# A change to a kernel

A Trainium2 kernel in Tile. Each change is traced through the code before it is run; then its result is given, and at the end why.

## The inputs

From the reference program:

~~~python
D_MODEL = 1024
BATCH = 1
SEQ = 1024
DEPTH = 1
GRID_W = 64
CTX_LEN = 256
N_Q_HEADS = 8
N_KV_HEADS = 2
HEAD_DIM = 64
GROUP = N_Q_HEADS // N_KV_HEADS
ATTN_DIM = N_Q_HEADS * HEAD_DIM
KV_DIM = N_KV_HEADS * HEAD_DIM
CONV_DIM = D_MODEL - ATTN_DIM
MIX_DIM = ATTN_DIM + CONV_DIM
CONV_K = 3
OFF_K = ATTN_DIM
OFF_V = OFF_K + KV_DIM
OFF_B = OFF_V + KV_DIM
OFF_C = OFF_B + CONV_DIM
OFF_U = OFF_C + CONV_DIM
MIX_IN_DIM = OFF_U + CONV_DIM
D_FF = 2816
N_MOD = 9
ROPE_THETA = 10000.0
Q_BLOCK = 128
ATTN_SCALE = HEAD_DIM ** -0.5
EPS = 1e-6
kernel_name = "hybrid_dit_attn_shortconv_macaron"
_drawn_inputs = setup_inputs
def setup_inputs(seed: int = 0) -> dict:
    key = jax.random.key(seed)
    ks = jax.random.split(key, 24)
    f32 = jnp.float32
    nrm = lambda k, shape, s: jax.random.normal(k, shape, f32) * s
    gain = lambda k, shape: 1.0 + 0.05 * jax.random.normal(k, shape, f32)
    return {
        "x": nrm(ks[0], (BATCH, SEQ, D_MODEL), 1.0),
        "c": nrm(ks[1], (BATCH, D_MODEL), 1.0),
        "ctx": nrm(ks[2], (BATCH, CTX_LEN, D_MODEL), 1.0),
        "c_ctx": nrm(ks[3], (D_MODEL,), 1.0),
        "w_ada": nrm(ks[4], (DEPTH, D_MODEL, N_MOD * D_MODEL), 0.5 * D_MODEL ** -0.5),
        "b_ada": nrm(ks[5], (DEPTH, N_MOD * D_MODEL), 0.02),
        "norm_ffn1": gain(ks[6], (DEPTH, D_MODEL)),
        "w_ffn1_in": nrm(ks[7], (DEPTH, D_MODEL, 2 * D_FF), D_MODEL ** -0.5),
        "w_ffn1_out": nrm(ks[8], (DEPTH, D_FF, D_MODEL), D_FF ** -0.5),
        "norm_mix": gain(ks[9], (DEPTH, D_MODEL)),
        "w_mix_in": nrm(ks[10], (DEPTH, D_MODEL, MIX_IN_DIM), D_MODEL ** -0.5),
        "q_norm": gain(ks[11], (DEPTH, HEAD_DIM)),
        "k_norm": gain(ks[12], (DEPTH, HEAD_DIM)),
        "conv_w": nrm(ks[13], (DEPTH, CONV_K, CONV_DIM), CONV_K ** -0.5),
        "attn_out_norm": gain(ks[14], (DEPTH, ATTN_DIM)),
        "conv_out_norm": gain(ks[15], (DEPTH, CONV_DIM)),
        "w_mix_out": nrm(ks[16], (DEPTH, MIX_DIM, D_MODEL), MIX_DIM ** -0.5),
        "norm_ffn2": gain(ks[17], (DEPTH, D_MODEL)),
        "w_ffn2_in": nrm(ks[18], (DEPTH, D_MODEL, 2 * D_FF), D_MODEL ** -0.5),
        "w_ffn2_out": nrm(ks[19], (DEPTH, D_FF, D_MODEL), D_FF ** -0.5),
        "final_norm": gain(ks[20], (D_MODEL,)),
    }
def setup_inputs(seed=0):
    import zlib
    import numpy as np
    out = dict(_drawn_inputs(seed))
    spreads = {}
    factors = {'ctx': 3.343,
     'norm_ffn1': 7.09,
     'norm_mix': 3.115,
     'q_norm': 8.0,
     'k_norm': 8.0,
     'attn_out_norm': 26.546,
     'conv_out_norm': 24.854,
     'norm_ffn2': 7.902}
    for name, (base, spread) in spreads.items():
        noise = np.random.default_rng([zlib.crc32(name.encode()), seed]).standard_normal(out[name].shape)
        drawn = base * np.exp(spread * noise) if base else spread * noise
        out[name] = __import__('jax').numpy.asarray(drawn.astype(out[name].dtype))
    for name, factor in factors.items():
        out[name] = (out[name] * factor).astype(out[name].dtype)
    return out
~~~

## The kernel

This version passes the check below.

~~~python
from contextlib import ExitStack
import concourse.bass as bass
from concourse import mybir
from concourse._compat import with_exitstack
F32 = mybir.dt.float32
F32R = mybir.dt.float32r
AF = mybir.ActivationFunctionType
ALU = mybir.AluOpType
AX = mybir.AxisListType
P = 128
D = 1024
KD = D // P
SEQ = 1024
CTX = 256
DFF = 2816
NF = DFF // P
HD = 64
EPS = 1e-6
SCALE = HD ** -0.5
NKEY = SEQ + CTX
NKT = NKEY // P
@with_exitstack
def layer_kernel(
    ctx: ExitStack,
    tc,
    x_d,
    c_d,
    ctx_d,
    cctx_d,
    wada_d,
    bada_d,
    nf1_d,
    wi1_d,
    wo1_d,
    nmix_d,
    wmi_d,
    qn_d,
    kn_d,
    conv_d,
    an_d,
    cn_d,
    wmo_d,
    nf2_d,
    wi2_d,
    wo2_d,
    fin_d,
    const_d,
    rope_d,
    out_d,
):
    nc = tc.nc
    pe, act, dve, sp = nc.tensor, nc.scalar, nc.vector, nc.sync
    base = ctx.enter_context(tc.tile_pool(name="base", bufs=1))
    wp = ctx.enter_context(tc.tile_pool(name="wp", bufs=1))
    tp = ctx.enter_context(tc.tile_pool(name="tp", bufs=1))
    def slot(tag, shape, dt, name):
        return base.tile(shape, dt, tag=tag, name=name)
    def t2(name, shape=None, dt=F32):
        return tp.tile(shape or [P, 512], dt, tag="t2", name=name, bufs=6)
    cst = base.tile([P, 148], F32, name="cst")
    sp.dma_start(cst, const_d)
    ident = cst[:, 0:128]
    ones1 = cst[:, 128:129]
    blk2 = cst[:, 130:132]
    epst = base.tile([P, 1], F32, name="epst")
    dve.memset(epst, EPS)
    oh = base.tile([P, 4, 4], F32R, name="oh")
    ohf = cst[:, 132:148].rearrange("p (a b) -> p a b", a=4)
    act.copy(oh, ohf)
    rows = tp.tile([P, P], F32, tag="t2", name="rows", bufs=6)
    crow = tp.tile([16, P], F32, tag="t2", name="crow", bufs=6)
    sp.dma_start(crow[0:8, :], c_d.rearrange("o (a b) -> (o a) b", b=P))
    sp.dma_start(crow[8:16, :], cctx_d.rearrange("(a b) -> a b", b=P))
    dve.memset(rows, 0.0)
    r0 = 0
    off = {}
    for nm, ap, n in (
        ("b", bada_d, 72), ("nf1", nf1_d, 8), ("nmix", nmix_d, 8), ("nf2", nf2_d, 8),
        ("fin", fin_d, 8), ("an", an_d, 4), ("cn", cn_d, 4),
    ):
        src = ap.rearrange("o (a b) -> (o a) b", b=P) if nm != "fin" else ap.rearrange("(a b) -> a b", b=P)
        sp.dma_start(rows[r0:r0 + n, :], src)
        off[nm] = r0
        r0 += n
    sp.dma_start(rows[r0:r0 + 12, :], conv_d.rearrange("t (a b) -> (t a) b", b=P))
    off["cw"] = r0
    r0 += 12
    for nm, ap in (("qn", qn_d), ("kn", kn_d)):
        sp.dma_start(rows[r0:r0 + 1, 0:64], ap)
        sp.dma_start(rows[r0:r0 + 1, 64:128], ap)
        off[nm] = r0
        r0 += 1
    cols = base.tile([P, P], F32, name="cols")
    cs = base.tile([P, 2, 8], F32, name="cs")
    mod = base.tile([P, 2, 9, 8], F32, name="mod")
    amod = base.tile([P, 2, 3, 8], F32, name="amod")
    qgain = base.tile([P, 1], F32, name="qgain")
    def col(nm, i=0, n=1):
        return cols[:, off[nm] + i:off[nm] + i + n]
    xs_d = [tc.dram_tile([P, KD, 512], F32, name=f"xs{b}") for b in range(2)]
    psum = ctx.enter_context(tc.tile_pool(name="ps", bufs=1, space=bass.MemoryType.PSUM))
    psbufs = {"in": 4, "o": 3, "m": 1}
    def ps(tag, shape, name):
        return psum.tile(shape, F32, tag=tag, name=name, bufs=psbufs[tag])
    pt0 = ps("m", [P, 16], "pt0")
    pe.transpose(pt0, crow[0:16, :], ident[0:16, 0:16])
    act.activation(cs.rearrange("p a b -> p (a b)"), pt0, AF.Silu)
    pt1 = ps("m", [P, P], "pt1")
    pe.transpose(pt1, rows, ident)
    dve.tensor_copy(cols, pt1)
    dve.tensor_scalar(qgain, col("qn"), SCALE, None, op0=ALU.mult)
    def raw(name):
        return wp.tile([P, 1024], F32, tag="raw", name=name, bufs=3)
    def finish_mod(j, ms):
        for m in ms:
            if m in (1, 4, 7):
                i = (1, 4, 7).index(m)
                nm = ("nf1", "nmix", "nf2")[i]
                dve.scalar_tensor_tensor(amod[:, j, i, :], mod[:, j, m, :], 1.0, col(nm, 0, 8),
                                         op0=ALU.add, op1=ALU.mult)
            if m in (2, 8):
                dve.tensor_scalar(mod[:, j, m, :], mod[:, j, m, :], 0.5, None, op0=ALU.mult)
    def ada_head_steps():
        pm = [ps("in", [2, 512], f"pm{i}") for i in range(4)]
        for k in range(KD):
            for m in range(2):
                w = raw("wa")
                sp.dma_start(w, wada_d[k * P:(k + 1) * P, m * D:(m + 1) * D])
                for hh in range(2):
                    pe.matmul(pm[2 * m + hh], cs[:, :, k], w[:, hh * 512:(hh + 1) * 512],
                              start=(k == 0), stop=(k == KD - 1))
            yield
        mrow = slot("A3", [2, 4, 512], F32, "mrow")
        for i in range(4):
            act.copy(mrow[:, i, :], pm[i])
        pc = ps("m", [P, 2, 8, 2], "pc")
        for m in range(2):
            for d in range(8):
                pe.transpose(pc[:, m, d, :], mrow[:, 2 * m + d // 4, (d % 4) * P:(d % 4 + 1) * P],
                             ident[0:2, 0:2])
        for j in range(2):
            dve.tensor_tensor(mod[:, j, 0:2, :], pc[:, :, :, j],
                              col("b", 0, 16).rearrange("p (m d) -> p m d", m=2), op=ALU.add)
            finish_mod(j, (0, 1))
        yield
    def ada_steps(pairs):
        n = len(pairs)
        acc = slot("A2", [P, n, 1024], F32, "acc")
        for m in sorted(set(m for _, m in pairs)):
            idx = [i for i, (_, mm) in enumerate(pairs) if mm == m]
            for k in range(KD):
                w = raw("wa")
                sp.dma_start(w, wada_d[k * P:(k + 1) * P, m * D:(m + 1) * D])
                for i in idx:
                    j = pairs[i][0]
                    if k == 0:
                        dve.tensor_scalar(acc[:, i, :], w, cs[:, j, k:k + 1], None, op0=ALU.mult)
                    else:
                        dve.scalar_tensor_tensor(acc[:, i, :], w, cs[:, j, k:k + 1], acc[:, i, :],
                                                 op0=ALU.mult, op1=ALU.add)
                yield
        rowt = slot("A3", [n, 2, 512], F32, "rowt")
        for hh in range(2):
            pr = ps("m", [n, 512], "pr")
            for i in range(n):
                hi = t2("ahi", dt=F32R)
                lo = t2("alo", dt=F32R)
                a = acc[:, i, hh * 512:(hh + 1) * 512]
                act.copy(hi, a)
                dve.tensor_tensor(lo, a, hi.bitcast(F32), op=ALU.subtract)
                pe.matmul(pr, oh[:, i, 0:n], hi, start=(i == 0), stop=False)
                pe.matmul(pr, oh[:, i, 0:n], lo, start=False, stop=(i == n - 1))
            act.copy(rowt[:, hh, :], pr)
            yield
        pc = ps("m", [P, 8, n], "pc2")
        for d in range(8):
            pe.transpose(pc[:, d, :], rowt[:, d // 4, (d % 4) * P:(d % 4 + 1) * P], ident[0:n, 0:n])
        for i, (j, m) in enumerate(pairs):
            dve.tensor_tensor(mod[:, j, m, :], pc[:, :, i], col("b", 8 * m, 8), op=ALU.add)
        for i, (j, m) in enumerate(pairs):
            finish_mod(j, (m,))
        yield
    class Blk:
        pass
    def mkblk(name, N, j, t0, xtags, htags):
        b = Blk()
        b.name, b.N, b.j, b.t0, b.htags = name, N, j, t0, htags
        if len(xtags) == 2:
            b.x = [slot(t, [P, 4, N], F32, f"x_{name}") for t in xtags]
        else:
            t = slot(xtags[0], [P, 8, N], F32, f"x_{name}")
            b.x = [t[:, 0:4, :], t[:, 4:8, :]]
        return b
    def xd(b, d):
        return b.x[d // 4][:, d % 4, :]
    def load_x(b, src):
        for t in range(b.N // P):
            xt = tp.tile([P, 1024], F32, tag="hh", name="xtok", bufs=2)
            sp.dma_start(xt, src[t * P:(t + 1) * P, :])
            for half in range(2):
                pt = ps("o", [P, 4, P], "ptx")
                for d in range(4):
                    pe.transpose(pt[:, d, :], xt[:, (half * 4 + d) * P:(half * 4 + d + 1) * P], ident)
                act.copy(b.x[half][:, :, t * P:(t + 1) * P], pt)
            yield
    def rstd_bcast(s, N, nfeat, name):
        nt = N // P
        ss = ps("m", [P, nt], "ss")
        for t in range(nt):
            pe.matmul(ss[:, t:t + 1], s[:, t * P:(t + 1) * P], ones1, start=True, stop=True)
        sd = tp.tile([P, nt], F32, tag="sd", name="sd", bufs=2)
        act.activation(sd, ss, AF.Sqrt, scale=1.0 / nfeat, bias=epst)
        rs = tp.tile([P, nt], F32, tag="rs", name="rs", bufs=2)
        dve.reciprocal(rs, sd)
        rb = ps("m", [P, N], "rb")
        for t in range(nt):
            pe.matmul(rb[:, t * P:(t + 1) * P], rs[:, t:t + 1].to_broadcast([P, P]), ident,
                      start=True, stop=True)
        r = tp.tile([P, N], F32, tag="rbs", name="rbs", bufs=1)
        act.copy(r, rb)
        return r
    def sumsq(chunks, N):
        s = t2("ssum", [P, N])
        act.activation(s, chunks[0], AF.Square)
        for ch in chunks[1:]:
            q = t2("sq", [P, N])
            act.activation(q, ch, AF.Square)
            dve.tensor_tensor(s, s, q, op=ALU.add)
        return s
    def split_h(b, dt_name):
        hi = slot(b.htags[0], [P, KD, b.N], F32R, f"h{b.name}h")
        lo = slot(b.htags[1], [P, KD, b.N], F32R, f"h{b.name}l")
        return hi, lo
    def norm_mod_steps(b, which):
        N = b.N
        s = t2("ssum", [P, N])
        act.activation(s, xd(b, 0), AF.Square)
        for d in range(1, KD):
            q = t2("sq", [P, N])
            act.activation(q, xd(b, d), AF.Square)
            dve.tensor_tensor(s, s, q, op=ALU.add)
            if d % 2 == 1:
                yield
        r = rstd_bcast(s, N, D, b.name)
        yield
        hi, lo = split_h(b, "h")
        sh = (0, 3, 6)[which]
        for d in range(KD):
            t = t2("nt", [P, N])
            dve.scalar_tensor_tensor(t, xd(b, d), amod[:, b.j, which, d:d + 1], r,
                                     op0=ALU.mult, op1=ALU.mult)
            bias = mod[:, b.j, sh, d:d + 1]
            act.activation(hi[:, d, :], t, AF.Identity, bias=bias)
            dve.scalar_tensor_tensor(lo[:, d, :], t, bias, hi[:, d, :].bitcast(F32),
                                     op0=ALU.add, op1=ALU.subtract)
            if d % 2 == 1:
                yield
        b.h = (hi, lo)
        yield
    def norm_mod(b, which):
        for _ in norm_mod_steps(b, which):
            pass
    def wunit(src, shape3, name):
        r = raw("wr")
        rv = r.rearrange("p (a b) -> p a b", a=shape3) if shape3 else r
        sp.dma_start(rv, src)
        w = wp.tile([P, 2, 1024], F32R, tag="wu", name=name, bufs=5)
        act.copy(w[:, 0, :], r)
        dve.tensor_tensor(w[:, 1, :], r, w[:, 0, :].bitcast(F32), op=ALU.subtract)
        return w
    def wcols(w_d, c0, name):
        return wunit(w_d[:, c0:c0 + P].rearrange("(k p) c -> p k c", p=P), KD, name)
    def wrows(w_d, r0, name):
        return wunit(w_d[r0:r0 + P, :], None, name)
    def proj(pt, w, b):
        hi, lo = b.h
        for k in range(KD):
            wh = w[:, 0, k * P:(k + 1) * P]
            wl = w[:, 1, k * P:(k + 1) * P]
            pe.matmul(pt, wh, hi[:, k, :], start=(k == 0), stop=False)
            pe.matmul(pt, wh, lo[:, k, :], start=False, stop=False)
            pe.matmul(pt, wl, hi[:, k, :], start=False, stop=(k == KD - 1))
    class FFN:
        def __init__(self, blocks, wi, wo, gm):
            self.blocks, self.wi, self.wo, self.gm = blocks, wi, wo, gm
            self.T = sum(b.N for b in blocks)
            self.offs = {}
            o = 0
            for b in blocks:
                self.offs[b.name] = o
                o += b.N
            self.st = [dict() for _ in range(NF)]
        def load(self, f):
            st = self.st[f]
            if "g" not in st:
                st["g"] = wcols(self.wi, f * P, "wg")
                st["u"] = wcols(self.wi, DFF + f * P, "wu_")
        def load_o(self, f):
            self.st[f]["o"] = wrows(self.wo, f * P, "wo")
        def gate(self, f, b):
            st = self.st[f]
            if "hh" not in st:
                st["hh"] = tp.tile([P, 2, self.T], F32R, tag="hh", name="hh", bufs=2)
            st["pg" + b.name] = ps("in", [P, b.N], "pg")
            proj(st["pg" + b.name], st["g"], b)
        def up(self, f, b):
            st = self.st[f]
            pu = ps("in", [P, b.N], "pu")
            proj(pu, st["u"], b)
            hh, o = st["hh"], self.offs[b.name]
            sg = t2("sg", [P, b.N])
            act.activation(sg, st["pg" + b.name], AF.Silu)
            dve.tensor_tensor(sg, sg, pu, op=ALU.mult)
            act.copy(hh[:, 0, o:o + b.N], sg)
            dve.tensor_tensor(hh[:, 1, o:o + b.N], sg, hh[:, 0, o:o + b.N].bitcast(F32), op=ALU.subtract)
        def out(self, f, b, d, c0=0, n=None):
            st = self.st[f]
            n = n or b.N
            w, hh, o = st["o"], st["hh"], self.offs[b.name] + c0
            po = ps("o", [P, n], "po")
            wh = w[:, 0, d * P:(d + 1) * P]
            wl = w[:, 1, d * P:(d + 1) * P]
            pe.matmul(po, wh, hh[:, 0, o:o + n], start=True, stop=False)
            pe.matmul(po, wh, hh[:, 1, o:o + n], start=False, stop=False)
            pe.matmul(po, wl, hh[:, 0, o:o + n], start=False, stop=True)
            xv = xd(b, d)[:, c0:c0 + n]
            dve.scalar_tensor_tensor(xv, po, mod[:, b.j, self.gm, d:d + 1], xv, op0=ALU.mult, op1=ALU.add)
        def run(self, side=None, first_split=False, tail=None):
            blocks = self.blocks
            for f in range(NF):
                self.load(f)
                if f == 0 and first_split:
                    self.load(1)
                    for b in blocks:
                        for ff in range(2):
                            self.gate(ff, b)
                            self.up(ff, b)
                    groups = []
                elif f == 1 and first_split:
                    groups = []
                elif f == NF - 1 and tail is not None:
                    tail(f)
                    return
                else:
                    groups = [(k, b) for b in blocks for k in (self.gate, self.up)]
                chunks = [(b, d) for b in blocks for d in range(KD)] if f > 0 else []
                ng = max(len(groups), 1)
                per = -(-len(chunks) // ng)
                for i in range(ng):
                    if groups:
                        groups[i][0](f, groups[i][1])
                    for b, d in chunks[i * per:(i + 1) * per]:
                        self.out(f - 1, b, d)
                self.load_o(f)
                if side is not None:
                    side(f)
            for b in blocks:
                for d in range(KD):
                    self.out(NF - 1, b, d)
    def adv(gen, n=1):
        for _ in range(n):
            if next(gen, "end") == "end":
                return False
        return True
    L0 = mkblk("0", 512, 0, 0, ("X0a", "X0b"), ("A0", "A1"))
    L1 = mkblk("1", 512, 0, 512, ("X1a", "X1b"), ("A2", "A3"))
    CX = mkblk("c", 256, 1, 1024, ("XCa", "XCb"), ("HC0", "HC1"))
    gx0 = load_x(L0, x_d[0:512])
    gxc = load_x(CX, ctx_d)
    ga = ada_head_steps()
    for k in range(KD):
        adv(ga)
        if k < 4:
            adv(gx0)
    adv(gx0, 9)
    adv(ga, 9)
    norm_mod(L0, 0)
    adv(gxc, 9)
    norm_mod(CX, 0)
    gens = [
        ada_steps([(0, 2), (1, 2)]),
        load_x(L1, x_d[512:1024]),
        ada_steps([(0, 3), (0, 4), (1, 3), (1, 4)]),
        ada_steps([(0, 5), (0, 6), (0, 7), (0, 8)]),
    ]
    def side_a(f):
        n = 11 if f == 0 else 3
        for _ in range(n):
            while gens and not adv(gens[0]):
                gens.pop(0)
        if f == NF - 1:
            while gens:
                if not adv(gens[0]):
                    gens.pop(0)
            norm_mod(L1, 0)
    FFN([L0, CX], wi1_d, wo1_d, 2).run(side_a, first_split=True)
    kst_cc = []
    v_c = base.tile([P, 2, 2, P], F32R, name="v_c")
    def qk_raw(pt, N, gain, dst, ss):
        act.activation(dst, pt, AF.Identity, scale=gain)
        sq = t2("qsq", [P, N])
        act.activation(sq, pt, AF.Square)
        for t in range(N // P):
            pe.matmul(ss[:, t, :], sq[:, t * P:(t + 1) * P], blk2, start=True, stop=True)
    def qk_rs(ss, nt, name):
        n = nt * 2
        sd = tp.tile([P, 32], F32, tag="sd", name=name + "sd", bufs=2)
        act.activation(sd[:, 0:n], ss.rearrange("p a b -> p (a b)"), AF.Sqrt, scale=1.0 / HD, bias=epst)
        rs = tp.tile([P, 32], F32, tag="rs", name=name + "rs", bufs=2)
        dve.reciprocal(rs[:, 0:n], sd[:, 0:n])
        return rs[:, 0:n].rearrange("p (a b) -> p a b", b=2)
    def qk_scale(g, N, rs, tabs, dst):
        nt = N // P
        rx = t2("rx", [P, nt, 2, HD])
        dve.tensor_copy(rx, rs.unsqueeze(3).to_broadcast([P, nt, 2, HD]))
        rb = ps("o", [P, N], "qrb")
        for t in range(nt):
            pe.matmul(rb[:, t * P:(t + 1) * P], rx[:, t].rearrange("p a b -> p (a b)"), ident,
                      start=True, stop=True)
        if tabs is not None:
            ct, st = tabs
            sw = t2("qsw", [P, N])
            gp = g.rearrange("(a b) n -> a b n", b=2)
            wp_ = sw.rearrange("(a b) n -> a b n", b=2)
            sp.dma_start(wp_[:, 0, :], gp[:, 1, :])
            sp.dma_start(wp_[:, 1, :], gp[:, 0, :])
            dve.tensor_tensor(g, g, ct, op=ALU.mult)
            dve.tensor_tensor(sw, sw, st, op=ALU.mult)
            dve.tensor_tensor(g, g, sw, op=ALU.add)
        dve.tensor_tensor(dst, g, rb, op=ALU.mult)
    def expand_k(kf, kst, c0, N):
        for g in range(2):
            src = kf[g * HD:(g + 1) * HD, :]
            hi0 = kst[g][g * HD:(g + 1) * HD, 0, c0:c0 + N]
            for r in range(2):
                act.copy(kst[g][r * HD:(r + 1) * HD, 0, c0:c0 + N], src)
            for r in range(2):
                dve.tensor_tensor(kst[g][r * HD:(r + 1) * HD, 1, c0:c0 + N], src, hi0.bitcast(F32),
                                  op=ALU.subtract)
    def make_v(pt, N, vt, t0):
        vf = t2("vf", [P, N])
        act.copy(vf, pt)
        nt = N // P
        pv = ps("o", [P, nt, P], "pvt")
        for t in range(nt):
            pe.transpose(pv[:, t, :], vf[:, t * P:(t + 1) * P], ident)
        for g in range(2):
            src = pv[:, :, g * HD:(g + 1) * HD]
            hi = vt[:, t0:t0 + nt, g, 0:HD]
            act.copy(hi, src)
            dve.tensor_tensor(vt[:, t0:t0 + nt, g, HD:P], src, hi.bitcast(F32), op=ALU.subtract)
    def ctx_kv():
        kt_ = slot("XCb", [P, 2, 2, CTX], F32R, "kstc")
        kst_cc.extend([kt_[:, 0], kt_[:, 1]])
        kst_c = kst_cc
        w = wcols(wmi_d, 512, "wk")
        pt = ps("in", [P, CTX], "pk")
        proj(pt, w, CX)
        kf = t2("kfc", [P, CTX])
        ss = ps("m", [P, 2, 2], "kss")
        qk_raw(pt, CTX, col("kn"), kf, ss)
        qk_scale(kf, CTX, qk_rs(ss, 2, "kc"), None, kf)
        expand_k(kf, kst_c, 0, CTX)
        w = wcols(wmi_d, 640, "wv")
        pt = ps("in", [P, CTX], "pv")
        proj(pt, w, CX)
        make_v(pt, CTX, v_c, 0)
    def spill(b, i):
        for h in range(2):
            sp.dma_start(xs_d[i][:, 4 * h:4 * h + 4, :], b.x[h])
    gens_b = [norm_mod_steps(CX, 1), norm_mod_steps(L0, 1)]
    kv_done = []
    def side_b(f):
        if f >= 1:
            for _ in range(2):
                if gens_b and not adv(gens_b[0]):
                    gens_b.pop(0)
                    if len(gens_b) == 1:
                        ctx_kv()
                    else:
                        spill(L0, 0)
    FFN([L1], wi1_d, wo1_d, 2).run(side_b)
    assert not gens_b
    norm_mod(L1, 1)
    spill(L1, 1)
    cu = [slot(f"HC{i}", [P, 2, SEQ + 2], F32, f"cu{i}") for i in range(2)]
    for i in range(2):
        dve.memset(cu[i][:, :, 0:1], 0.0)
        dve.memset(cu[i][:, :, SEQ + 1:SEQ + 2], 0.0)
    sT = [None, None]
    def cu_proj(b, j):
        w = wcols(wmi_d, 1280 + j * P, "wc")
        pc = ps("in", [P, 512], "pcc")
        proj(pc, w, b)
        ct = t2("cgate")
        act.copy(ct, pc)
        w = wcols(wmi_d, 1792 + j * P, "wuu")
        pu = ps("in", [P, 512], "puu")
        proj(pu, w, b)
        dve.tensor_tensor(cu[j // 2][:, j % 2, 1 + b.t0:1 + b.t0 + 512], ct, pu, op=ALU.mult)
    def b_proj(b, j):
        w = wcols(wmi_d, 768 + j * P, "wb")
        pb = ps("in", [P, 512], "pbb")
        proj(pb, w, b)
        return pb
    def conv_do(i, j, dst):
        t0 = 512 * i
        z = cu[j // 2][:, j % 2, :]
        dve.tensor_scalar(dst, z[:, t0:t0 + 512], col("cw", j), None, op0=ALU.mult)
        dve.scalar_tensor_tensor(dst, z[:, t0 + 1:t0 + 513], col("cw", 4 + j), dst,
                                 op0=ALU.mult, op1=ALU.add)
        dve.scalar_tensor_tensor(dst, z[:, t0 + 2:t0 + 514], col("cw", 8 + j), dst,
                                 op0=ALU.mult, op1=ALU.add)
    tabs = {}
    def btabs(i):
        if i not in tabs:
            tabs[i] = slot("XCa", [P, 2, 512], F32, "tabs")
            sp.dma_start(tabs[i], rope_d[:, :, 512 * i:512 * i + 512])
        return tabs[i][:, 0, :], tabs[i][:, 1, :]
    def k_proj(b, i, dst):
        w = wcols(wmi_d, 512, "wk")
        pt = ps("in", [P, 512], "pk")
        proj(pt, w, b)
        ss = ps("m", [P, 4, 2], "kss")
        qk_raw(pt, 512, col("kn"), dst, ss)
        qk_scale(dst, 512, qk_rs(ss, 4, "k"), btabs(i), dst)
    def v_proj(b, i, vt):
        w = wcols(wmi_d, 640, "wv")
        pt = ps("in", [P, 512], "pv")
        proj(pt, w, b)
        make_v(pt, 512, vt, 4 * i)
    def q_proj(b, i, qf):
        ss = ps("m", [P, 16, 2], "qss")
        for t in range(4):
            w = wcols(wmi_d, t * P, "wq")
            pt = ps("in", [P, 512], "pq")
            proj(pt, w, b)
            qk_raw(pt, 512, qgain, qf[:, t, :], ss[:, 4 * t:4 * t + 4, :])
        return qk_rs(ss, 16, "q")
    def q_rope(i, qf, rs, t):
        qk_scale(qf[:, t, :], 512, rs[:, 4 * t:4 * t + 4, :], btabs(i), qf[:, t, :])
    def expand_q(qf, qst, t):
        e, o = qst[:, 2 * t, :], qst[:, 2 * t + 1, :]
        act.copy(e[0:64, :], qf[0:64, :])
        act.copy(o[64:128, :], qf[64:128, :])
        dve.tensor_tensor(e[64:128, :], qf[0:64, :], e[0:64, :].bitcast(F32), op=ALU.subtract)
        dve.tensor_tensor(o[0:64, :], qf[64:128, :], o[64:128, :].bitcast(F32), op=ALU.subtract)
    sT[0] = tp.tile([P, 4, 512], F32, tag="hh", name="sT0", bufs=2)
    for j in range(4):
        cu_proj(L0, j)
        act.copy(sT[0][:, j, :], b_proj(L0, j))
    q0 = slot("X0a", [P, 4, 512], F32, "q0")
    rs0 = q_proj(L0, 0, q0)
    k0 = slot("X1b", [P, 512], F32, "k0")
    v_l = slot("X1a", [P, 8, 2, P], F32R, "v_l")
    k_proj(L0, 0, k0)
    v_proj(L0, 0, v_l)
    qst = [slot(f"A{i}", [P, 8, 512], F32R, f"qst{i}") for i in range(2)]
    sT[1] = tp.tile([P, 4, 512], F32, tag="hh", name="sT1", bufs=2)
    for j in range(4):
        q_rope(0, q0, rs0, j)
        cu_proj(L1, j)
        expand_q(q0[:, j, :], qst[0], j)
        t = t2("cv")
        conv_do(0, j, t)
        dve.tensor_tensor(sT[0][:, j, :], sT[0][:, j, :], t, op=ALU.mult)
        conv_do(1, j, sT[1][:, j, :])
    q1 = slot("X0b", [P, 4, 512], F32, "q1")
    rs1 = q_proj(L1, 1, q1)
    k1 = t2("k1")
    k_proj(L1, 1, k1)
    kst = [slot(f"HC{g}", [P, 2, SEQ], F32R, f"kst{g}") for g in range(2)]
    expand_k(k0, kst, 0, 512)
    expand_k(k1, kst, 512, 512)
    v_proj(L1, 1, v_l)
    for j in range(4):
        pb = b_proj(L1, j)
        dve.tensor_tensor(sT[1][:, j, :], sT[1][:, j, :], pb, op=ALU.mult)
        if j < 3:
            q_rope(1, q1, rs1, j)
            expand_q(q1[:, j, :], qst[1], j)
    aT = [slot(f"X0{'ab'[i]}", [P, 4, 512], F32, f"aT{i}") for i in range(2)]
    KTS = ((0, 1, 2), (3, 4), (5, 6, 7), (8, 9))
    def soft(qt, g, h, pdst, rsum):
        i, qc = qt // 4, (qt % 4) * P
        q = qst[i][:, 4 * g + h, qc:qc + P]
        mx = tp.tile([P, 3], F32, tag="mx", name="mx", bufs=4)
        sp_ = []
        for c in range(3):
            n = 512 if c < 2 else CTX
            t = ps("in", [P, n], "s_")
            sp_.append(t)
            for r in range(2):
                ks = kst[g][:, r, c * 512:(c + 1) * 512] if c < 2 else kst_cc[g][:, r, :]
                pe.matmul(t, q, ks, start=(r == 0), stop=(r == 1))
            dve.tensor_reduce(mx[:, c:c + 1], t, axis=AX.X, op=ALU.max)
        nm = tp.tile([P, 1], F32, tag="nm", name="nm", bufs=4)
        dve.tensor_reduce(nm, mx, axis=AX.X, op=ALU.max, negate=True)
        for c in range(3):
            n = 512 if c < 2 else CTX
            act.activation(pdst[:, c * 512:c * 512 + n], sp_[c], AF.Exp, bias=nm,
                           accum_out=rsum[:, h, c:c + 1])
    def tp_t(ptiles, kt):
        pt = ps("o", [P, 4, P], "pT")
        for h in range(4):
            pe.transpose(pt[:, h, :], ptiles[h][:, kt * P:(kt + 1) * P], ident)
        hi = t2("pth", dt=F32R)
        lo = t2("ptl", dt=F32R)
        ptf = pt.rearrange("p a b -> p (a b)")
        act.copy(hi, ptf)
        dve.tensor_tensor(lo, ptf, hi.bitcast(F32), op=ALU.subtract)
        return hi, lo
    def tp_v(g, pv, kt, hl):
        v = v_l[:, kt, g, :] if kt < 8 else v_c[:, kt - 8, g, :]
        pe.matmul(pv, v, hl[0], start=(kt == 0), stop=False)
        pe.matmul(pv, v, hl[1], start=False, stop=(kt == NKT - 1))
    def attn_end(qt, g, pv, rsum):
        i, qc = qt // 4, (qt % 4) * P
        rt = tp.tile([P, 4], F32, tag="rt", name="rt", bufs=2)
        dve.tensor_reduce(rt, rsum, axis=AX.X, op=ALU.add)
        rr = tp.tile([P, 4], F32, tag="rr", name="rr", bufs=2)
        dve.reciprocal(rr, rt)
        rx = t2("rx", [P, 4, HD])
        act.copy(rx, rr.unsqueeze(2).to_broadcast([P, 4, HD]))
        rbp = ps("o", [P, 2, P], "rbp")
        for e in range(2):
            pe.matmul(rbp[:, e, :], rx[:, 2 * e:2 * e + 2].rearrange("p a b -> p (a b)"), ident,
                      start=True, stop=True)
        tm = t2("atm", [HD, 4, P])
        pvv = pv.rearrange("p (a b) -> p a b", a=4)
        act.copy(tm, pvv[HD:P])
        dst = aT[i][:, 2 * g:2 * g + 2, qc:qc + P]
        for e in range(2):
            dve.tensor_tensor(dst[e * HD:(e + 1) * HD], pvv[0:HD, e::2, :], tm[:, e::2, :], op=ALU.add)
        dve.tensor_tensor(dst, dst, rbp, op=ALU.mult)
    def back(prev, kts):
        qt, g, ptiles, rsum, st = prev
        if "pv" not in st:
            st["pv"] = ps("m", [P, 512], "pvo")
        for kt in kts:
            hl = tp_t(ptiles, kt)
            if "pend" in st:
                tp_v(g, st["pv"], *st["pend"])
            st["pend"] = (kt, hl)
        if kts[-1] == NKT - 1:
            tp_v(g, st["pv"], *st["pend"])
            attn_end(qt, g, st["pv"], rsum)
    prev = None
    for gi in range(16):
        qt, g = gi // 2, gi % 2
        big = slot(("A2", "A3")[gi % 2], [P, 3, 1280], F32, "pbig")
        sm = wp.tile([P, 1280], F32, tag="wu", name="psm", bufs=5)
        ptiles = [big[:, 0, :], big[:, 1, :], big[:, 2, :], sm]
        rsum = tp.tile([P, 4, 3], F32, tag="rsum", name="rsum", bufs=3)
        for h in range(4):
            soft(qt, g, h, ptiles[h], rsum)
            if gi == 0 and h == 0:
                q_rope(1, q1, rs1, 3)
                expand_q(q1[:, 3, :], qst[1], 3)
            if prev is not None:
                back(prev, KTS[h])
        prev = (qt, g, ptiles, rsum, {})
    for h in range(4):
        back(prev, KTS[h])
    def mix_norm(i, tags):
        hi = slot(tags[0], [P, KD, 512], F32R, f"mh{i}")
        lo = slot(tags[1], [P, KD, 512], F32R, f"ml{i}")
        for src, o, nm in ((aT[i], 0, "an"), (sT[i], 4, "cn")):
            s = sumsq([src[:, j, :] for j in range(4)], 512)
            r = rstd_bcast(s, 512, 512, "m")
            for j in range(4):
                t = t2("mt")
                dve.scalar_tensor_tensor(t, src[:, j, :], col(nm, j), r, op0=ALU.mult, op1=ALU.mult)
                act.copy(hi[:, o + j, :], t)
                dve.tensor_tensor(lo[:, o + j, :], t, hi[:, o + j, :].bitcast(F32), op=ALU.subtract)
        return hi, lo
    def reload(b, i, tags):
        b.x = [slot(t, [P, 4, 512], F32, f"x_{b.name}") for t in tags]
        for h in range(2):
            sp.dma_start(b.x[h], xs_d[i][:, 4 * h:4 * h + 4, :])
    def mix_out(b):
        for d in range(KD):
            w = wcols(wmo_d, d * P, "wmo")
            po = ps("o", [P, 512], "pmo")
            proj(po, w, b)
            dve.scalar_tensor_tensor(xd(b, d), po, mod[:, 0, 5, d:d + 1], xd(b, d),
                                     op0=ALU.mult, op1=ALU.add)
    reload(L0, 0, ("X1a", "X1b"))
    L0.h = mix_norm(0, ("A2", "A3"))
    L1.h = mix_norm(1, ("A0", "A1"))
    reload(L1, 1, ("X0a", "X0b"))
    F2 = FFN([L0, L1], wi2_d, wo2_d, 8)
    mix_out(L0)
    L0.htags = ("A2", "A3")
    L1.htags = ("A0", "A1")
    mix_out(L1)
    F2.load(0)
    norm_mod(L0, 2)
    norm_mod(L1, 2)
    dg = slot("XCa", [P, KD, P], F32, "dg")
    for d in range(KD):
        act.activation(dg[:, d, :], ident, AF.Copy, scale=col("fin", d))
    def final(b, c0, n):
        nt = n // P
        s = sumsq([xd(b, d)[:, c0:c0 + n] for d in range(KD)], n)
        ss = ps("m", [P, nt], "fss")
        for t in range(nt):
            pe.matmul(ss[:, t:t + 1], s[:, t * P:(t + 1) * P], ones1, start=True, stop=True)
        sd = tp.tile([P, nt], F32, tag="sd", name="fsd", bufs=2)
        act.activation(sd, ss, AF.Sqrt, scale=1.0 / D, bias=epst)
        rs = tp.tile([P, nt], F32, tag="rs", name="frs", bufs=2)
        dve.reciprocal(rs, sd)
        for t in range(nt):
            ot = wp.tile([P, 1024], F32, tag="wu", name="ot", bufs=5)
            c = c0 + t * P
            for half in range(2):
                pt = ps("in", [P, 4, P], "pto")
                for d in range(4):
                    pe.matmul(pt[:, d, :], b.x[half][:, d, c:c + P], dg[:, 4 * half + d, :],
                              start=True, stop=True)
                o = ot[:, half * 512:(half + 1) * 512]
                pf = pt.rearrange("p a b -> p (a b)")
                if half == 0:
                    act.activation(o, pf, AF.Copy, scale=rs[:, t:t + 1])
                else:
                    dve.tensor_scalar(o, pf, rs[:, t:t + 1], None, op0=ALU.mult)
            sp.dma_start(out_d[b.t0 + c:b.t0 + c + P, :], ot)
    def tail(f):
        F2.gate(f, L0)
        F2.up(f, L0)
        F2.load_o(f)
        for d in range(KD):
            F2.out(f - 1, L0, d)
        F2.gate(f, L1)
        for d in range(KD):
            F2.out(f, L0, d)
        F2.up(f, L1)
        final(L0, 0, 512)
        for d in range(KD):
            F2.out(f - 1, L1, d)
        for c0 in (0, 256):
            for d in range(KD):
                F2.out(f, L1, d, c0, 256)
            final(L1, c0, 256)
    F2.run(None, first_split=True, tail=tail)
_INS = ['x', 'c', 'ctx', 'c_ctx', 'w_ada', 'b_ada', 'norm_ffn1', 'w_ffn1_in', 'w_ffn1_out', 'norm_mix',
        'w_mix_in', 'q_norm', 'k_norm', 'conv_w', 'attn_out_norm', 'conv_out_norm', 'w_mix_out',
        'norm_ffn2', 'w_ffn2_in', 'w_ffn2_out', 'final_norm']
_SQUEEZE = {'x', 'ctx', 'w_ada', 'w_ffn1_in', 'w_ffn1_out', 'w_mix_in', 'conv_w', 'w_mix_out',
            'w_ffn2_in', 'w_ffn2_out'}
def _constants():
    import numpy as np
    cst = np.zeros((P, 148), np.float32)
    cst[:, 0:128] = np.eye(P, dtype=np.float32)
    cst[:, 128] = 1.0
    cst[0:64, 130] = 1.0
    cst[64:128, 131] = 1.0
    for i in range(4):
        cst[:, 132 + 4 * i + i] = 1.0
    n_freq = HD // 4
    inv = (np.float32(10000.0) ** (-np.arange(n_freq, dtype=np.float32) / np.float32(n_freq))).astype(np.float32)
    t = np.arange(SEQ)
    row = (t // 64).astype(np.float32)
    colu = (t % 64).astype(np.float32)
    ang = np.concatenate([row[:, None] * inv, colu[:, None] * inv], axis=-1)
    cos, sin = np.cos(ang), np.sin(ang)
    rope = np.zeros((P, 2, SEQ), np.float32)
    for p in range(P):
        i = (p % HD) // 2
        rope[p, 0] = cos[:, i]
        rope[p, 1] = sin[:, i] if p % 2 else -sin[:, i]
    return cst, rope
def _build(arrays):
    import numpy as np
    import concourse.bacc as bacc
    import concourse.tile as tile
    nc = bacc.Bacc("TRN2", target_bir_lowering=False, num_devices=1)
    args = [nc.dram_tensor(n, a.shape, mybir.dt.from_np(a.dtype), kind="ExternalInput").ap()
            for n, a in arrays.items()]
    out = nc.dram_tensor("out_0_dram", (SEQ, D), F32, kind="ExternalOutput").ap()
    with tile.TileContext(nc) as tc:
        layer_kernel(tc, *args, out)
    return nc
def _arrays(inputs):
    import numpy as np
    arrays = {}
    for name in _INS:
        a = np.ascontiguousarray(np.asarray(inputs[name]))
        if name in _SQUEEZE:
            a = a.reshape(a.shape[1:])
        arrays[f"in_{name}_dram"] = a
    cst, rope = _constants()
    arrays["in_const_dram"] = cst
    arrays["in_rope_dram"] = rope
    return arrays
def kernel(**inputs):
    from concourse.bass_utils import run_bass_kernel_spmd as run
    arrays = _arrays(inputs)
    nc = _build(arrays)
    r = run(nc, [arrays], core_ids=[0])
    return r.results[0]["out_0_dram"].reshape(1, SEQ, D)
~~~

## The check

Each version is built for the chip and then run in the instruction-level simulator with its race detector on. The run must end, and the outputs must be finite and agree with the reference within bounds. A version can fail by a data race, a semaphore race, a deadlock, NaN or inf, wrong values, a read of memory that it has not written, or a refusal by the build. The simulator fills memory that was never written with NaN and refuses most reads of bytes that still belong to an earlier tile. Tile gives a tile its slot at its first write; tiles of one tag take their slots in the order in which the code first writes them, while other ready work may be reordered; a deadlock over slots is found when the kernel is built.

## Change 1, to the kernel above

~~~diff
--- before.py
+++ after.py
@@ -573,13 +573,15 @@
     expand_k(k0, kst, 0, 512)
     expand_k(k1, kst, 512, 512)
     v_proj(L1, 1, v_l)
-    for j in range(4):
+    def b1(j):
         pb = b_proj(L1, j)
         dve.tensor_tensor(sT[1][:, j, :], sT[1][:, j, :], pb, op=ALU.mult)
-        if j < 3:
-            q_rope(1, q1, rs1, j)
-            expand_q(q1[:, j, :], qst[1], j)
-    aT = [slot(f"X0{'ab'[i]}", [P, 4, 512], F32, f"aT{i}") for i in range(2)]
+    def q1_rope(j):
+        q_rope(1, q1, rs1, j)
+        expand_q(q1[:, j, :], qst[1], j)
+    b1(0)
+    q1_rope(0)
+    aT = [None, None]
     KTS = ((0, 1, 2), (3, 4), (5, 6, 7), (8, 9))
     def soft(qt, g, h, pdst, rsum):
         i, qc = qt // 4, (qt % 4) * P
@@ -629,6 +631,8 @@
         tm = t2("atm", [HD, 4, P])
         pvv = pv.rearrange("p (a b) -> p a b", a=4)
         act.copy(tm, pvv[HD:P])
+        if aT[i] is None:
+            aT[i] = slot(("X0a", "X0b")[i], [P, 4, 512], F32, f"aT{i}")
         dst = aT[i][:, 2 * g:2 * g + 2, qc:qc + P]
         for e in range(2):
             dve.tensor_tensor(dst[e * HD:(e + 1) * HD], pvv[0:HD, e::2, :], tm[:, e::2, :], op=ALU.add)
@@ -645,27 +649,10 @@
         if kts[-1] == NKT - 1:
             tp_v(g, st["pv"], *st["pend"])
             attn_end(qt, g, st["pv"], rsum)
-    prev = None
-    for gi in range(16):
-        qt, g = gi // 2, gi % 2
-        big = slot(("A2", "A3")[gi % 2], [P, 3, 1280], F32, "pbig")
-        sm = wp.tile([P, 1280], F32, tag="wu", name="psm", bufs=5)
-        ptiles = [big[:, 0, :], big[:, 1, :], big[:, 2, :], sm]
-        rsum = tp.tile([P, 4, 3], F32, tag="rsum", name="rsum", bufs=3)
-        for h in range(4):
-            soft(qt, g, h, ptiles[h], rsum)
-            if gi == 0 and h == 0:
-                q_rope(1, q1, rs1, 3)
-                expand_q(q1[:, 3, :], qst[1], 3)
-            if prev is not None:
-                back(prev, KTS[h])
-        prev = (qt, g, ptiles, rsum, {})
-    for h in range(4):
-        back(prev, KTS[h])
     def mix_norm(i, tags):
         hi = slot(tags[0], [P, KD, 512], F32R, f"mh{i}")
         lo = slot(tags[1], [P, KD, 512], F32R, f"ml{i}")
-        for src, o, nm in ((aT[i], 0, "an"), (sT[i], 4, "cn")):
+        for src, o, nm in ((sT[i], 4, "cn"), (aT[i], 0, "an")):
             s = sumsq([src[:, j, :] for j in range(4)], 512)
             r = rstd_bcast(s, 512, 512, "m")
             for j in range(4):
@@ -678,24 +665,48 @@
         b.x = [slot(t, [P, 4, 512], F32, f"x_{b.name}") for t in tags]
         for h in range(2):
             sp.dma_start(b.x[h], xs_d[i][:, 4 * h:4 * h + 4, :])
-    def mix_out(b):
-        for d in range(KD):
-            w = wcols(wmo_d, d * P, "wmo")
-            po = ps("o", [P, 512], "pmo")
-            proj(po, w, b)
-            dve.scalar_tensor_tensor(xd(b, d), po, mod[:, 0, 5, d:d + 1], xd(b, d),
-                                     op0=ALU.mult, op1=ALU.add)
-    reload(L0, 0, ("X1a", "X1b"))
-    L0.h = mix_norm(0, ("A2", "A3"))
-    L1.h = mix_norm(1, ("A0", "A1"))
-    reload(L1, 1, ("X0a", "X0b"))
+    def mix_out(b, d):
+        w = wcols(wmo_d, d * P, "wmo")
+        po = ps("in", [P, 512], "pmo")
+        proj(po, w, b)
+        dve.scalar_tensor_tensor(xd(b, d), po, mod[:, 0, 5, d:d + 1], xd(b, d),
+                                 op0=ALU.mult, op1=ALU.add)
+    prev = None
+    for gi in range(16):
+        qt, g = gi // 2, gi % 2
+        sm = wp.tile([P, 1280], F32, tag="wu", name="psm", bufs=5)
+        if gi == 0:
+            ptiles = [slot("X0a", [P, 1280], F32, "p0"), slot("X1b", [P, 1280], F32, "p1"), sm,
+                      wp.tile([P, 1280], F32, tag="wu", name="psm", bufs=5)]
+        else:
+            big = slot(("A2", "A3")[gi % 2], [P, 3, 1280], F32, "pbig")
+            ptiles = [big[:, 0, :], big[:, 1, :], big[:, 2, :], sm]
+        rsum = tp.tile([P, 4, 3], F32, tag="rsum", name="rsum", bufs=3)
+        for h in range(4):
+            soft(qt, g, h, ptiles[h], rsum)
+            if gi == 0 and h < 3:
+                b1(h + 1)
+                q1_rope(h + 1)
+            if prev is not None:
+                back(prev, KTS[h])
+        prev = (qt, g, ptiles, rsum, {})
+    L0.h = mix_norm(0, ("A0", "A2"))
+    reload(L0, 0, ("X1b", "X0a"))
+    for h in range(4):
+        back(prev, KTS[h])
+        mix_out(L0, 2 * h)
+        mix_out(L0, 2 * h + 1)
+    L1.h = mix_norm(1, ("A1", "A3"))
+    reload(L1, 1, ("X1a", "X0b"))
     F2 = FFN([L0, L1], wi2_d, wo2_d, 8)
-    mix_out(L0)
-    L0.htags = ("A2", "A3")
-    L1.htags = ("A0", "A1")
-    mix_out(L1)
+    L0.htags = ("A0", "A2")
+    L1.htags = ("A1", "A3")
+    gn = norm_mod_steps(L0, 2)
+    for d in range(KD):
+        mix_out(L1, d)
+        adv(gn, 2)
     F2.load(0)
-    norm_mod(L0, 2)
+    adv(gn, 99)
     norm_mod(L1, 2)
     dg = slot("XCa", [P, KD, P], F32, "dg")
     for d in range(KD):
~~~

### Trace

1. The hunks in order.
 - Hunk 1: the `b_proj(L1, j)` loop becomes `b1(j)` and `q1_rope(j)`. Only j=0 runs up front, and `aT` starts as `[None, None]`. Touches `sT[1]`, `q1`, `qst[1]`, `rs1`, L1.h (A2, A3).
 - Hunk 2: `attn_end` makes `aT[i]` on X0a or X0b when first needed.
 - Hunk 3: the attention loop moves down, and `mix_norm` handles `sT` before `aT`.
 - Hunk 4, helpers: `mix_out(b, d)` takes one d and uses PSUM tag "in" instead of "o".
 - Hunk 4, group 0: its probabilities go to X0a, X1b and two "wu" tiles, with b1/q1_rope 1..3 inside it.
 - Hunk 4, tail: `mix_norm(0)` on A0/A2, reload of L0 on X1b/X0a, the last `back` interleaved with `mix_out(L0, ..)`, L1 on A1/A3 and X1a/X0b, new htags, and `norm_mod_steps(L0, 2)` interleaved with `mix_out(L1, d)`.

2. Coverage of j. `b1(0)` and `q1_rope(0)` run first. At gi=0, `if gi == 0 and h < 3` gives h=0,1,2 and so j=1,2,3. All four columns of `sT[1]` and `qst[1]` are produced. The first `soft` to read `qst[1]` has `i = qt // 4` = 1, at gi=8. Groups 0..7 read `qst[0]`, filled in the earlier loop with `q_rope(0, ...)`. The order holds.

3. Is L1.h still intact at b1(3)? L1 has htags ("A2","A3"), so `proj` in `b_proj` reads both tags. At gi=0 the tiles are X0a, X1b and two wu; A2 and A3 are not taken. The first new tile on them is at gi=1, `slot("A3", [P, 3, 1280])`, whose first write is the Exp of `soft` at gi=1, h=0, after b1(3) in code order. A2 follows at gi=2. The release of `h1l` depends only on matmuls issued before, so no cycle forms.

4. Group 0 storage. X0a held `q0`. Its last readers are `q_rope(0, q0, rs0, 3)` and `expand_q(q0[:, 3, :], ...)`, both in the earlier loop. X1b held `k0`, last read by `expand_k(k0, kst, 0, 512)`, also earlier. The new tiles have 1280 fp32 = 5120 bytes; both tags already carry [P,4,512] = 8192 bytes, and wu carries [P,2,1024] = 8192 bytes. There is no space growth. Slices reach `c*512 + n` = 1024+256 = 1280, exactly the width.

5. Can wu starve? First writes at gi=0 run: w(b1 1), w(b1 2), psm for h=2, w(b1 3), psm for h=3. The weight tiles are released after their `proj`; two psm tiles stay until `back` reads kt=9 at gi=1, h=3. The third psm is written by `soft` at gi=1, h=3, making three live of five. A middle trip, gi=7, has at most two live. In the final back loop, one psm (gi=15) is held while `mix_out` takes weight tiles one at a time, leaving four slots. Slots come from whatever is free, so the eight weight tiles pass without waiting for the held one.

6. aT[0] on X0a while `p0` lives there. `attn_end` for group 0 runs at gi=1, h=3, after `for kt in kts: hl = tp_t(ptiles, kt)` has read kt=8 and 9. The remaining `tp_v` reads `hl` in t2, not `p0`. The first write to aT[0] is the `dve.tensor_tensor(dst[...])` after those transposes. So the slot wait is on earlier work only. aT[1] on X0b is first written by the back of gi=8, running in gi=9; `q1` was last read at gi=0, h=2. Is every byte of aT[0] written before `mix_norm(0)`? qt 0..3 with g 0,1 finish by gi=8, covering columns 0..511 and chunks 0..3. aT[0] is not recreated, since `aT[i] is None` is false later.

7. Group 15 is still open when `mix_norm(0, ("A0", "A2"))` runs. A0 is `qst[0]`, last read at gi=7. A2 is the pbig of gi=14, whose transposes finish in gi=15. Group 15 has 15 % 2 = 1, so its pbig is in A3, which is untouched. Each h tile is 8*512*4 = 16384 bytes; A2 already held 16384 bytes (`h1h`), so it fits.

8. PSUM tag "m" has one buffer. Does pvo block `rstd_bcast`? The pvo of gi=14 ends in `attn_end` at gi=15, h=3. The pvo of gi=15 is created in the first `back(prev, KTS[0])` of the final loop, after both ss/rb pairs of `mix_norm(0)`. Between its first and last `tp_v`, the interleaved `mix_out` uses only `ps("in", ...)`. `mix_norm(1)` asks for "m" after the loop. No nested request on that bank is found. Banks total 4+3+1 = 8, unchanged. The "in" rotation at gi=0 is three `s_` plus one `pb`; each `s_` frees at its Exp and `pb` at its multiply, all from earlier lines.

9. Reloads. `reload(L0, 0, ("X1b", "X0a"))`: X1b last held `p1`, read through gi=1; X0a holds aT[0], read by `mix_norm(0)` one line before. `v_l` in X1a is still needed by group 15, and L0 avoids it. `mix_norm(1, ("A1", "A3"))` comes after the last back, when `qst[1]` and pbig 15 are done; then `reload(L1, 1, ("X1a", "X0b"))` takes `v_l`, finished, and aT[1], just read. The reload is written ahead of the `wmo` loads, and its waits are on work that needs none of those loads. Spills come from `spill(L0, 0)` and `spill(L1, 1)`, unchanged; the halves still follow `xs_d[i][:, 4 * h:4 * h + 4, :]`.

10. mix_out coverage and feature order. h=0..3 gives d=0..7 through 2h and 2h+1. `mix_norm` writes `hi[:, o + j, :]` with o=4 for `sT` and o=0 for `aT`; swapping the two passes keeps the destinations. `sT[0]` and `sT[1]` hold both hh slots until read; the next hh tile is from `gate`, later.

11. Interleaved norm. `gn` first reads `xd(L0, ..)` after all eight L0 updates. It yields 4 (squares) + 1 + 4 + 1 = 10 times. `adv(gn, 2)` reaches `split_h` on the sixth advance, at d=2, and A0/A2 then hold the old L0.h, whose readers `mix_out(L0, 7)` precede. `mix_out(L1, d)` reads A1/A3. The generator ends by d=5 and `next(gen, "end")` tolerates more calls. `htags` are set before `gn` runs. Its "m" and t2 use meets nothing in `mix_out`, which takes raw, wu and "in".

12. Small rings. `rs1` is in tag "rs" with two buffers: `rs1`, then the k one, and the next "rs" comes in `mix_norm(0)`, after q1_rope(3). `attn_end` uses "rt" and "rr". For t2, at gi=0 `prev` is None, so `rx` and `qsw` compete with no pending pair; later at most a pending pair plus a new pair is live, four of six. In `mix_norm(0)` no pair is pending, since group 14 has ended. `tabs[1]` in XCa stays until `dg`, which comes later.

13. Weighing. Arithmetic and operand types are unchanged apart from placement. The riskiest new access is the early A0/A2 and X1b/X0a reuse while group 15 is open; it closes on `slot(("A2", "A3")[gi % 2], ...)` giving A3 to gi=15 and on `v_l` in X1a being reused only after the last `back`. No fault is found, so the forecast is a pass.

Verdict before the run: it passes the check (chance of passing: 92 in 100).

### Result

The version passed the check.

## Why change 1 passed

A near version deadlocked:

~~~text
DeadlockException: Deadlock detected!
Tile x_1_13318 (needed by I-13320, InstDMACopy from kernel.py::665) is waiting for a slot of tag 'X1a' of pool 'base' (bufs=1); all of that tag's slots are held by v_l_8761.
Tile wr_13004 (needed by I-13005, InstDMACopy from kernel.py::266) is waiting for a slot of tag 'raw' of pool 'wp' (bufs=3); all of that tag's slots are held by wr_12889, wr_12920, wr_12973.
Tile pbig_9543 (needed by I-9561, InstActivation from kernel.py::603) is waiting for a slot of tag 'A2' of pool 'base' (bufs=1); all of that tag's slots are held by h1h_8187.
[cut]
~~~

From that version to this one:

~~~diff
--- before.py
+++ after.py
@@ -582,5 +582,5 @@
     b1(0)
     q1_rope(0)
-    aT = [slot(f"X0{'ab'[i]}", [P, 4, 512], F32, f"aT{i}") for i in range(2)]
+    aT = [None, None]
     KTS = ((0, 1, 2), (3, 4), (5, 6, 7), (8, 9))
     def soft(qt, g, h, pdst, rsum):
@@ -632,4 +632,6 @@
         pvv = pv.rearrange("p (a b) -> p a b", a=4)
         act.copy(tm, pvv[HD:P])
+        if aT[i] is None:
+            aT[i] = slot(("X0a", "X0b")[i], [P, 4, 512], F32, f"aT{i}")
         dst = aT[i][:, 2 * g:2 * g + 2, qc:qc + P]
         for e in range(2):
@@ -673,7 +675,11 @@
     for gi in range(16):
         qt, g = gi // 2, gi % 2
-        big = slot(("A2", "A3")[gi % 2], [P, 3, 1280], F32, "pbig")
         sm = wp.tile([P, 1280], F32, tag="wu", name="psm", bufs=5)
-        ptiles = [big[:, 0, :], big[:, 1, :], big[:, 2, :], sm]
+        if gi == 0:
+            ptiles = [slot("X0a", [P, 1280], F32, "p0"), slot("X1b", [P, 1280], F32, "p1"), sm,
+                      wp.tile([P, 1280], F32, tag="wu", name="psm", bufs=5)]
+        else:
+            big = slot(("A2", "A3")[gi % 2], [P, 3, 1280], F32, "pbig")
+            ptiles = [big[:, 0, :], big[:, 1, :], big[:, 2, :], sm]
         rsum = tp.tile([P, 4, 3], F32, tag="rsum", name="rsum", bufs=3)
         for h in range(4):
~~~

The easiest place to break was group 0. The change moves `b1(1)` to `b1(3)` inside the first attention group, so L1.h (`h1h` and `h1l`, from htags ("A2", "A3")) must outlive the first Exp writes. The `if gi == 0:` branch protects it: `ptiles` lie on X0a, X1b and two wu tiles, and the first `pbig` comes at gi=1, on A3, after `b1(3)` has read both tags.

In the near version `big = slot(("A2", "A3")[gi % 2], ...)` also ran at gi=0. The message shows `pbig_9543`, needed by I-9561, an InstActivation, waiting for A2, held by `h1h_8187`. That tile is freed only after the `proj` of `b1(3)`, written after `soft` of h=2. The `s_` tiles of h=0 free only at their Exp; three of them hold three of the four "in" buffers, and the fourth, freed by the `pb` of `b1(1)`, goes to the first `s_` of h=1, so the second `s_` of h=1 and every later b1 stand behind the blocked Exp. That ring is likely the return path; the message does not name it. The `x_1` wait on `v_l_8761` and the full raw ring are likely consequences.

The deciding rule comes from the stated Tile behaviour and the message: a tile's first write waits until the old tile's readers are done, and tiles of one tag are first written in code order. In the kernel before the change, all four `b_proj(L1, j)` preceded attention.

On a chip. No chip run of this version is shown, and a pass in the simulator leaves that open.

The trace in hindsight. The forecast was right. Step 3 decided it: it asked whether L1.h still stands at `b1(3)` and closed on group 0 avoiding A2 and A3, which is exactly what the near version's message shows failing. Steps 4 and 5 settled the replacement storage, three live psm tiles of five at gi=1 included, and step 8 the "in" ring. Step 11 recounts correctly: ten yields, `split_h` on the sixth advance. The pass settles, for the build, the early A0/A2 and X1b/X0a reuse weighed in step 13. No step rested on left-out lines.

To carry over. When projections that read a long-lived tile are moved into a later loop, check that no tile first written in that loop before the last of those reads shares the tile's single-buffer tag.
